# A change to a kernel

A Trainium2 kernel in raw Bass. Each change is traced through the code before it is run; then its result is given, and at the end why.

## The inputs

From the reference program:

~~~python
D_MODEL = 1024
BATCH = 1
SEQ = 256
DEPTH = 2
HEAD_DIM = 64
Q_BLOCK = 128
ROPE_THETA = 10000.0
NORM_EPS = 1e-6
A_HEADS = 8
A_KV_HEADS = 2
IDX_HEADS = 4
IDX_DIM = 64
DSA_TOPK = 256
B_HEADS = 8
B_KV_HEADS = 2
SWA_WINDOW = 128
C_HEADS = 8
C_KV_HEADS = 2
CMP_STRIDE = 16
CMP_LEN = 2 * CMP_STRIDE
CMP_HIDDEN = 128
SLC_BLOCK = 64
SLC_TOPN = 16
NSA_WINDOW = 512
D_HEADS = 8
Q_LORA = 256
KV_LORA = 128
NOPE_DIM = 64
ROPE_DIM = 32
V_DIM = 64
N_EVEN = (DEPTH + 1) // 2
N_ODD = DEPTH // 2
AB_SPLITS = (A_HEADS * HEAD_DIM, A_KV_HEADS * HEAD_DIM, A_KV_HEADS * HEAD_DIM, IDX_HEADS * IDX_DIM, IDX_DIM, IDX_HEADS, A_HEADS * HEAD_DIM, B_HEADS * HEAD_DIM, B_KV_HEADS * HEAD_DIM, B_KV_HEADS * HEAD_DIM, B_HEADS * HEAD_DIM)
AB_COLS = sum(AB_SPLITS)
AB_WIDTH = (A_HEADS + B_HEADS) * HEAD_DIM
CD_SPLITS = (C_HEADS * HEAD_DIM,) + (C_KV_HEADS * HEAD_DIM,) * 6 + (C_HEADS * 3, C_HEADS * HEAD_DIM, Q_LORA, KV_LORA, ROPE_DIM, D_HEADS * V_DIM)
DEPTH_2 = 1
N_MOD = 6
def setup_inputs(seed=0):
    out = dict(first_inputs(seed))
    for name, value in second_inputs(seed + 1).items():
        if name != "x":
            out[name + "_2"] = value
    return out
def setup_inputs(seed=0):
    import zlib
    import numpy as np
    out = dict(_drawn_inputs(seed))
    spreads = {}
    factors = {'a_qk_norm': 8.0,
     'a_kidx_norm': 3.982,
     'b_qk_norm': 8.0,
     'b_sinks': 64.0,
     'cd_norm': 4.69,
     'c_q_norm': 8.0,
     'c_k_norm': 8.0,
     'c_cmp_pe': 4.367,
     'd_q_lat_norm': 8.0,
     'd_kv_lat_norm': 7.853,
     'd_nope_norm': 8.0,
     'd_rope_norm': 8.0,
     'norm1_g_2': 40.739,
     'lambda_q1_2': 8.0,
     'lambda_k1_2': 8.0,
     'lambda_q2_2': 3.318,
     'lambda_k2_2': 8.0,
     'subln_g_2': 200.0,
     'pool_scale_2': 4.389,
     'norm2_g_2': 24.718,
     'b_router_group_2': 44.443,
     'b_router_expert_2': 48.363,
     'final_g_2': 25.505}
    for name, (base, spread) in spreads.items():
        noise = np.random.default_rng([zlib.crc32(name.encode()), seed]).standard_normal(out[name].shape)
        drawn = base * np.exp(spread * noise) if base else spread * noise
        out[name] = jnp.asarray(drawn.astype(out[name].dtype))
    for name, factor in factors.items():
        out[name] = (out[name] * factor).astype(out[name].dtype)
    return out
~~~

## The kernel

This version passes the check below. Parts that the changes do not touch are left out, as marked.

~~~python
import math
from contextlib import ExitStack
import numpy as np
import concourse.bass as bass
from concourse import mybir
P = 128
D = 1024
SEQ = 256
NT = SEQ // P
KD = D // P
HD = 64
NEG = -1.0e30
REMOVED = -3.0e38
EPS = 1e-6
TOPK_ROUNDS = min(256, SEQ // 4) // 8
N_CMP = SEQ // 16 - 1
NE = 32
FC = 4
CAP = 32
QUADS = NE // 4
SLOTS = 6
SLOT = 4096
# ... lines 23 to 34 left out
CD_AT = [sum(CD_WIDTHS[:c]) for c in range(6)]
def columns(order):
    at, out = 0, {}
    for name, _, n in order:
        out[name] = at
        at += n
    return out, at
AB, AB_N = columns(AB_ORDER)
CD, CD_N = columns(CD_ORDER)
CONST_SIZES = [("ident", P), ("before", P), ("iota", CAP), ("cos64", NT * 64), ("sin64", NT * 64), ("cos32", NT * 32),
# ... lines 45 to 50 left out
def offsets(sizes):
    at, out = 0, {}
    for name, n in sizes:
        out[name] = (at, n)
        at += n
    return out, at
# ... lines 57 to 64 left out
def build(nc, x, ab_w, ab_out_w, cd_w, cmp_w1, cmp_w2, uq_w, ukv_w, cd_out_w, ada_w, ada_b, in_w, pool_mt, pool_w,
# ... lines 66 to 69 left out
    with ctx:
        def sb(name, shape, dt=F32):
            return ctx.enter_context(nc.sbuf_tensor(name, shape, dt))
        made = {}
        stage_of, before_stage = {}, {}
        def stages(suffix, adds):
            at = 0
            for tag, n in adds:
                stage_of[tag + suffix], before_stage[tag + suffix] = "all" + suffix, at
                at += n
# ... lines 80 to 88 left out
        def upto(name, n):
            return sem(name), before_stage.get(name, 0) + n
        def sem(name):
            name = stage_of.get(name, name)
            if name not in made:
                made[name] = ctx.enter_context(nc.semaphore("s_" + name))
            return made[name]
        ring = [sb(f"ring{i}", [P, SLOT]) for i in range(SLOTS)]
        X = sb("X", [P, NT, D])
        hT = sb("hT", [P, KD, SEQ])
        Y = sb("Y", [P, NT, AB_N])
        MOD = sb("MOD", [P, 6, D])
# ... lines 101 to 109 left out
        st = sb("st", [P, 64])
        st2 = sb("st2", [P, 64])
        rs = sb("rs", [P, 64])
# ... lines 113 to 128 left out
        WT = sb("WT", [P, NT, NE])
        banks = ctx.enter_context(nc.psum_tensor("banks", [P, 8, 512], F32))
        bank = [banks[:, i, :] for i in range(8)]
        MK = sb("MK", [P, NT, NE])
        PM = sb("PM", [P, NT, NE])
# ... lines 134 to 143 left out
        ident = const("ident")
        scrA = PB[:, :, :].rearrange("p a n -> p (a n)")
        scrB = PTB[:, :, :, :].rearrange("p a b n -> p (a b n)")
        mod_flat = MOD[:, :, :].rearrange("p a n -> p (a n)")
# ... lines 148 to 161 left out
        qt_flat = QT[:, :, :].rearrange("p a n -> p (a n)")
        def part(a, n, k=1):
            return qt_flat[:, a:a + n].rearrange("p (k n) -> p k n", k=k)
        XG = part(0, 1024, KD)
        SIG = qt_flat[64:128, 2048:2304]
        HID = qt_flat[0:64, 2304:2560]
        HG = qt_flat[:, 2560:2688]
        ones = qt_flat[:, 2688:2816]
        YE = qt_flat[:, 2816:3840]
# ... lines 171 to 176 stand in the diff
        def add_cols(tag, w, total, some=None, k=KD):
            for c in range(*(some or (0, -(-total // 512)))):
                n = min(512, total - 512 * c)
                chunks.append((f"{tag}{c}", [(0, k * n, k, rows(w, k)[:, :, 512 * c:512 * c + n])],
                               (f"{tag}_mm", 2 * c + 2)))
        def add_piece(tag, w, at, widths, c):
            n = widths[c]
            chunks.append((f"{tag}{c}", [(0, KD * n, KD, rows(w, KD)[:, :, at[c]:at[c] + n])], (f"{tag}_mm", 2 * c + 2)))
# ... lines 185 to 194 left out
        half, first = KD // 2 * AB_WIDTHS[0], rows(ab_w, KD)[:, :, 0:AB_WIDTHS[0]]
# ... lines 196 to 231 left out
        def weights(name):
            return ring[index[name] % SLOTS]
# ... lines 234 to 239 left out
        def eslot(j):
            return (E0 + j) % SLOTS
# ... lines 242 to 248 left out
        def expert_weight(e, s, j):
            if isinstance(e, int) and e == 2 and j == 0:
                return lambda k: probs[:, 512 * k:512 * k + 512]
            if isinstance(e, int) and e == 2 and j == 1:
                return lambda k: MOD[:, 1 + k // 2, 512 * (k % 2):512 * (k % 2) + 512]
            n = SLOT // (KD if j < 2 else FC)
            return lambda k: ring[eslot(3 * s + j)][:, n * k:n * k + n]
        def expert_landed(eng, e, s, i, j):
# ... lines 257 to 261 left out
            slot = eslot(3 * s + j)
# ... lines 263 to 265 left out
        def last_quad(q):
            return isinstance(q, int) and q == QUADS - 1
        def expert_of(q, s):
            return q * 4 + s, last_quad(q) and s == 3
        def hidden_psum(q):
            return bank[3] if last_quad(q) else bank[2][:, 256:512]
        def gathered_weight(q, s, j):
# ... lines 273 to 275 left out
            if (e, j) == (2, 2):
                return lambda c: (X[:, 0, :], X[:, 1, :], SMB[:, KD:KD + D], extra[:, :])[c]
# ... lines 278 to 280 left out
            if (e, j) == (3, 1):
                home = {at + i: a[:, 512 * i:512 * i + 512] for at, n, a in up3_homes for i in range(n)}
                return lambda k: home[k]
            return expert_weight(e, e % 2, j)
        def gathered_landed(eng, q, s, j):
            slot = eslot(3 * (s % 2) + j)
            if (s, j) == (2, 0):
                eng.wait_ge(*upto("ahead0", q * 16 + 16))
                return
            if not first_quad(q):
                if (s, j) == (0, 0):
                    eng.wait_ge(*upto(f"slot{slot}", q * 16 + (loads_of[slot] + 16)))
                    return
                skipped = 0 if s % 2 == 1 and j == 2 else 1
                eng.wait_ge(*upto(f"slot{slot}", q * 32 + (loads_of[slot] + 16 * (s // 2 + 1 - skipped))))
                return
            e = s
            ahead = {(2, 1): ("ahead1", 16), (2, 2): ("ahead2", 48), (3, 0): ("ahead3", 32),
                     (3, 1): ("ahead4", 16 * len(up3_homes))}
            if (e, j) in ahead:
                eng.wait_ge(*upto(*ahead[e, j]))
                return
            eng.wait_ge(*upto(f"slot{slot}", loads_of[slot] + 16 * (e // 2 + 1)))
# ... lines 304 to 312 left out
        def _(sp):
            def load_x(t):
                sp.dma_start(X[:, t, :], x[t * P:(t + 1) * P, :]).then_inc(sem(f"ld_x{t}"), 16)
# ... lines 316 to 319 left out
            sp.dma_start(ring[0][:, off:off + n].rearrange("p (k n) -> p k n", k=k), src).then_inc(sem("ld_first"), 16)
            for i, (name, parts, _) in enumerate(chunks):
# ... lines 322 to 328 left out
                for off, n, k, src in parts:
                    dst = ring[i % SLOTS][:, off:off + n].rearrange("p (k n) -> p k n", k=k)
# ... lines 331 to 340 left out
            srcs = [lambda e: gate_w[bass.ds(e, 1), :, :].rearrange("e (p k) f -> p (e k) f", k=KD),
                    lambda e: up_w[bass.ds(e, 1), :, :].rearrange("e (p k) f -> p (e k) f", k=KD),
                    lambda e: down_w[bass.ds(e, 1), :, :].rearrange("e (p c) n -> p (e c) n", c=FC)]
            def load_expert(j, e):
                k = KD if j % 3 < 2 else FC
                sp.dma_start(ring[eslot(j)][:, :].rearrange("p (k n) -> p k n", k=k), srcs[j % 3](e))\
                  .then_inc(sem(f"slot{eslot(j)}"), 16)
# ... lines 348 to 350 left out
            for j in range(6):
                if j == 4:
# ... lines 353 to 358 left out
                    sp.dma_start(extra[:, :].unsqueeze(1), down2[:, 3:4, :]).then_inc(sem("ahead2"), 16)
                    sp.wait_ge(*upto("esub", 2))
                    sp.dma_start(SMB[:, KD:KD + D].unsqueeze(1), down2[:, 2:3, :]).then_inc(sem("ahead2"), 16)
                if j == 5:
                    sp.wait_ge(*upto("post", U0[4]))
                    for at, n, dst in up3_homes:
                        sp.dma_start(dst.rearrange("p (k n) -> p k n", k=n), up3[:, at:at + n, :]).then_inc(sem("ahead4"), 16)
# ... lines 366 to 370 left out
            def load_pairs(slot_free):
# ... lines 372 to 377 left out
                with sp.Fori(2, NE // 2 - 1) as i:
# ... lines 379 to 384 left out
                for j in (2, 3, 4, 5):
                    slot_free(j, NE - 4 + j // 3)
                    load_expert(j, NE - 2 + j // 3)
            def load_gathered(j, e, freed_by):
                sp.wait_ge(*upto("g_down" if j % 3 == 2 else "g_gu", freed_by + 1))
                if e % 4 == 2 and j % 3 == 0:
                    load_third_gate(e)
                else:
                    load_expert(j, e)
            def dense_free(j, e):
                if j % 3 < 2:
                    sp.wait_ge(*upto("gu_mm", e * FC + FC))
# ... lines 397 to 400 left out
            with sp.If(crowded == 0):
                sp.dma_start(hT_flat.rearrange("p (k n) -> p k n", k=4), gate3[:, 0:4, :]).then_inc(sem("ahead3"), 16)
                sp.wait_ge(*upto("x_in", 2))
                sp.dma_start(X[:, :, :], down2[:, 0:2, :]).then_inc(sem("ahead2"), 16)
                for j in range(3):
                    load_gathered(j, 4, 0)
                load_gathered(5, 3, 1)
                load_gathered(3, 5, 1)
# ... lines 409 to 427 stand in the diff
                for c in range(2):
                    sp.wait_ge(*upto("out", 2 * t + c + 1))
                    sp.dma_start(out[t * P:(t + 1) * P, 512 * c:512 * c + 512], X[:, t, 512 * c:512 * c + 512])\
                      .then_inc(sem("st"), 16)
            sp.wait_ge(*upto("st", 32 * NT))
# ... lines 433 to 439 left out
        def _(pool):
            pool.memset(mhalf[:, :], -0.5).then_inc(sem("half"), 1)
            pool.wait_ge(*upto("half", 1))
            for n, (name, a, k) in enumerate(ROOTS):
                r = N_CMP if name == "kc" else P
                pool.wait_ge(*upto("ms", n + 1))
                pool.tensor_tensor(rs[0:r, a:a + k], st2[0:r, a:a + k], mhalf[0:r, a:a + k], ALU.pow)\
                    .then_inc(sem("root"), 1)
                if name == "dh1":
                    for t in range(NT):
# ... lines 450 to 452 left out
                        pool.tensor_tensor(q3, q3, small("gain_dq").unsqueeze(1).to_broadcast([P, 8, 96]), ALU.mult)\
                            .then_inc(sem("l_gain"), 1)
                        pool.tensor_tensor(k3[:, :, 0:64], k3[:, :, 0:64],
                                           small("gain_dk").unsqueeze(1).to_broadcast([P, 8, 64]), ALU.mult)\
                            .then_inc(sem("l_gain"), 1)
        @block.scalar
        def _(act):
            def sumsq(src, dst, name, scratch):
                act.activation(scratch, src, ACT.Square, accum_out=dst).then_inc(sem(name), 1)
# ... lines 462 to 466 left out
            def last_squares(t, c):
                n = 2 * t + c
                act.wait_ge(*upto("wout_x", 2 * c + t + 1))
                act.activation(part((1024, 1536, 2816, 3328)[n], 512)[:, 0, :], X[:, t, 512 * c:512 * c + 512], ACT.Square, scale=1.0 / 32,
                               accum_out=st[:, n:n + 1]).then_inc(sem("moe_ss"), 1)
            def turned_rows(tag, t, col=None):
                act.wait_ge(*upto(tag + "_T", 2 * t + 1))
                ts = slice(t * P, (t + 1) * P)
# ... lines 475 to 495 left out
            def squares_of_x(name, t, at=0):
                sumsq(X[:, t, :], st[:, at + t:at + t + 1], name + "_ss", Y[:, t, D:2 * D])
# ... lines 498 to 511 left out
            def evac_PT(u):
# ... lines 513 to 517 left out
                act.activation(PTB[:, u % 2, 0:nb, :], banks[:, b:b + nb, :], ACT.Copy).then_inc(sem("ptA"), 1)
# ... lines 519 to 538 left out
            def token_root(t):
                return rs[:, 60 + t:61 + t]
            act.wait_ge(*upto("ld_s", 16))
            act.activation(cs[:, 1, :], small("c_col"), ACT.Silu).then_inc(sem("c_e"), 1)
            def take(tag, at, widths, c, t, b, how=ACT.Copy, scale=1.0):
                act.wait_ge(*upto(tag + "_mm", 2 * c + t + 1))
                act.activation(Y[:, t, at[c]:at[c] + widths[c]], bank[b][:, 0:widths[c]], how, scale=scale)\
# ... lines 546 to 552 left out
            for t in range(NT):
                act.wait_ge(*upto("abin_mm", t + 1))
                act.activation(scrA[:, 512 + 64 * t:576 + 64 * t], bank[t][:, AB["ki"]:AB["ki"] + 64], ACT.Square,
                               scale=token_root(t), accum_out=st[:, 32 * t:32 * t + 1])
# ... lines 557 to 574 left out
            act.wait_ge(*upto("ms", ROOT["abk1"]))
# ... lines 576 to 603 left out
            def sum_squares(t, i, src, squares):
                act.activation(squares, src, ACT.Square, accum_out=st[:, 8 * t + i:8 * t + i + 1])
# ... lines 606 to 609 left out
            for t in range(NT):
                act.wait_ge(*upto("cdin_mm", t + 3))
                at = CD_AT[1]
                sum_squares(t, 1, bank[t][:, CD["ckv"] - at:CD["ckv"] - at + 128], qt_flat[:, 3072 + 128 * t:3200 + 128 * t])
                sum_squares(t, 2, bank[t][:, CD["kr"] - at:CD["kr"] - at + 32], qt_flat[:, 3328 + 32 * t:3360 + 32 * t])
                act.activation(scrA[:, 256 * t:256 * t + 256], bank[t][:, CD["ks"] - at:CD["ks"] - at + 256], ACT.Square)\
# ... lines 616 to 626 left out
            act.activation(hcT[:, 32:160].rearrange("p (g r n) -> p g r n", g=2, r=4),
                           bank[6][:, 32:64].rearrange("p (g n) -> p g n", g=2).unsqueeze(2).to_broadcast([P, 2, 4, 16]),
# ... lines 629 to 723 left out
            def silu_gates(e, first=False):
                for c in range(FC):
                    act.wait_ge(*upto("gu_mm", e * FC + (c + 1)))
                    if c == 0 and not first:
                        act.wait_ge(*upto("hid", e * FC))
# ... lines 729 to 739 left out
            def take_hidden(e):
# ... lines 741 to 743 left out
                act.activation(HG, hidden_psum(e // 4)[:, 0:128], ACT.Copy).then_inc(sem("g_hc"), 1)
            act.wait_ge(*upto("flag", 1))
            crowded = act.value_load(crowd[0:1, 0:1], min_val=0, max_val=1)
            with act.If(crowded == 0):
                for e in range(NE):
                    gathered_silu(e)
                    take_hidden(e)
# ... lines 751 to 759 stand in the diff
                    silu_gates(e)
                for t in range(NT):
                    act.wait_ge(*upto("res", t + 1))
                    squares_of_x("fin", t)
        @block.vector
        def _(v):
            count = {}
            def go(ins, name):
                ins.then_inc(sem(name), 1)
                count[name] = count.get(name, 0) + 1
# ... lines 770 to 773 left out
            def means(k, scale, rws=P, a=0, eps=EPS):
                go(v.tensor_scalar(st2[0:rws, a:a + k], st[0:rws, a:a + k], scale, eps, ALU.mult, ALU.add), "ms")
            def rooted():
                roots[0] += 1
                v.wait_ge(*upto("root", roots[0]))
            def root(k, scale, rws=P):
                means(k, scale, rws)
                rooted()
# ... lines 782 to 795 left out
            def scale_x(name, t, rows_=None):
                v.wait_ge(*upto(name + "_ss", t + 1))
                means(1, 1.0 / D, a=t)
                rooted()
                if rows_ is None:
                    go(v.tensor_scalar(Y[:, t, 0:D], X[:, t, :], rs[:, t:t + 1], None, ALU.mult), name + "_xn")
                else:
                    go(v.scalar_tensor_tensor(out=Y[:, t, 0:D], in0=Y[:, t, 0:D], scalar=rs[:, t:t + 1],
                                              in1=MOD[:, rows_[1], :], op0=ALU.mult, op1=ALU.add), name + "_xn")
            def add_x(tag, j, gate=None, scale=None):
                product = part(0, 512)[:, 0, :] if tag == "wout" else tmp[:, :]
                c, t = j // 2, j % 2
                cols = slice(512 * c, 512 * c + 512)
                v.wait_ge(*upto(tag + "_mm", j + 1))
                src = bank[j % 4][:, :]
                if gate is not None:
                    link(v.tensor_tensor(product, src, MOD[:, gate, cols], ALU.mult))
                    src = product
                link(v.tensor_tensor(X[:, t, cols], X[:, t, cols], src, ALU.add), tag + "_x")
                if scale is not None:
                    link(v.tensor_tensor(Y[:, t, cols], X[:, t, cols], MOD[:, scale, cols], ALU.mult))
# ... lines 817 to 832 left out
            def bc_heads(ap, n, d=HD, rws=P):
                return ap.unsqueeze(1).to_broadcast([rws, n, d])
            def bc_dim(ap, n, d=HD, rws=P):
                return ap.unsqueeze(2).to_broadcast([rws, n, d])
            def rope(z, n, cos, sin, dim, a, b, last, rws=P):
# ... lines 838 to 841 left out
                if last:
                    go(v.tensor_tensor(z, a, b, ALU.add), last)
# ... lines 844 to 848 left out
            def max_unit(u):
# ... lines 850 to 852 left out
                o = slice(4 * u, 4 * u + 4)
                scale = 96 ** -0.5 if kind == "D" else 0.125
                b = 2 * (u % 2)
                link(v.tensor_reduce(mx[:, o].rearrange("p (g r) -> p g r", g=2),
                                     banks[:, b:b + 2, 0:2 * K].rearrange("p g (r k) -> p g r k", r=2), AX.X, ALU.max))
# ... lines 858 to 866 left out
            def post(u):
                kind, g, t = ALL_UNITS[u]
                o = slice(4 * u, 4 * u + 4)
# ... lines 870 to 875 left out
                if kind in "SW":
# ... lines 877 to 931 left out
            def ada(c):
                v.wait_ge(*upto("ada_s", c + 1))
                v.wait_ge(*upto("ld_b", 16 if c < 7 else 32 if c < 10 else 48))
                cols = mod_flat[:, 512 * c:512 * c + 512]
                link(v.tensor_tensor(cols, cols, ada_bank(c)[:, :], ALU.add), "ada_v")
            def expert_rows(u):
                if u == U0[3] + 3:
                    arrived(v, "pool")
                    link(v.scalar_tensor_tensor(out=MOD[:, 4, :], in0=MOD[:, 4, :], scalar=1.0,
                                                in1=weights("pool")[:, 2560:2560 + D], op0=ALU.add, op1=ALU.mult),
                         "G_rows")
            def latent_sums(t):
                v.wait_ge(*upto("d_sq", 2 * t + 2))
                sq = Dsq[:, t, 0:768].rearrange("p (h d) -> p h d", h=8)
                s0 = st[:, 24 * t:24 * t + 24]
                go(v.tensor_reduce(s0[:, 0:8], sq[:, :, 0:64], AX.X, ALU.add), "dve")
                link(v.tensor_reduce(s0[:, 8:16], sq[:, :, 64:96], AX.X, ALU.add))
                go(v.tensor_reduce(s0[:, 16:24], heads(Dsq[:, t, 768:1280], 8), AX.X, ALU.add), "dve")
                link(v.tensor_scalar(s0[:, 8:16], s0[:, 8:16], 2.0, None, ALU.mult))
                means(24, 1.0 / HD, a=24 * t)
# ... lines 952 to 1028 left out
            def queries(c, t):
                v.wait_ge(*upto("ab_sq", 2 * c + t + 1))
                a, at = 32 * t + (5, 13)[c - 2], (1024, 0)[c - 2] + 512 * t
# ... lines 1032 to 1117 left out
                go(v.tensor_scalar(m0[:, 3:7], s0[:, 3:7], 1.0 / HD, EPS, ALU.mult, ALU.add), "ms")
# ... lines 1119 to 1201 left out
            def compressed_shift(t):
                s0 = st[:, 24 * t:24 * t + 24]
                v.wait_ge(*upto("c_score", t + 1))
                pc = tmp[:, 128 * t:128 * t + 128].rearrange("p (h n) -> p h n", h=8)
                late = C[:, cm + 16 * t:cm + 16 * t + N_CMP].unsqueeze(1).unsqueeze(1).to_broadcast([P, 2, 4, N_CMP])
# ... lines 1207 to 1209 left out
                link(v.tensor_reduce(s0[:, 0:8], pc[:, :, 0:N_CMP], AX.X, ALU.max))
# ... lines 1211 to 1213 left out
            def compressed_sums(t):
                s0 = st[:, 24 * t:24 * t + 24]
# ... lines 1216 to 1220 left out
                link(v.tensor_reduce(s0[:, 8:16], pc[:, :, 0:N_CMP], AX.X, ALU.add))
# ... lines 1222 to 1225 left out
            def compressed_outputs():
                for t in range(NT):
                    compressed_sums(t)
                for t in range(NT):
                    v.wait_ge(*upto("c_pv", t + 1))
                    link(v.tensor_tensor(heads(Y[:, t, 0:512], 8), heads(bank[6 - t][:, :], 8),
                                         bc_dim(st[:, 24 * t + 16:24 * t + 24], 8), ALU.mult), "c_done")
# ... lines 1233 to 1253 left out
            link(v.scalar_tensor_tensor(out=MOD[:, 1, :], in0=MOD[:, 1, :], scalar=1.0, in1=weights("rows")[:, 0:D],
# ... lines 1255 to 1267 left out
            link(v.tensor_scalar(MOD[:, 0, :], weights("rows")[:, D:2 * D], math.sqrt(D), None, ALU.mult), "final_row")
# ... lines 1269 to 1301 left out
            def last_norm(t):
                v.wait_ge(*upto("moe_ss", 3 + t))
                go(v.tensor_scalar(st2[:, t:t + 1], st[:, 2 * t:2 * t + 1], st[:, 2 * t + 1:2 * t + 2], EPS, ALU.add, ALU.add), "ms")
                rooted()
                go(v.scalar_tensor_tensor(out=Y[:, t, 0:D], in0=Y[:, t, 0:D], scalar=rs[:, t:t + 1],
                                          in1=MOD[:, 3, :], op0=ALU.mult, op1=ALU.add), "moe_xn")
            def choose_experts(t):
# ... lines 1309 to 1314 left out
                link(v.tensor_reduce(best_group[:, 0:1], groups, AX.X, ALU.max))
                link(v.match_replace(rt[:, t, 3, 0:8], best_group, rt[:, t, 1, 0:8], REMOVED))
                link(v.tensor_scalar(rt[:, t, 3, 8:12], rt[:, t, 3, 0:4], 0.5 * REMOVED, NEG, ALU.is_gt, ALU.mult))
                link(v.tensor_tensor(by_group, by_group, rt[:, t, 3, 8:12].unsqueeze(2).to_broadcast([P, 4, 8]), ALU.add))
# ... lines 1319 to 1323 left out
            def place(t):
                v.wait_ge(*upto("place", t + 1))
                link(v.tensor_tensor(PM[:, t, :], PM[:, t, :], bank[2][:, NE * t:NE * t + NE], ALU.add))
                v.tensor_tensor(SEL[:, t, :].rearrange("p (s n) -> p s n", s=4),
                                const("iota").unsqueeze(1).to_broadcast([P, 4, CAP]),
                                PM[:, t, 0:4].unsqueeze(2).to_broadcast([P, 4, CAP]), ALU.is_equal).then_inc(sem("g_sel"), 1)
            def weights_of_experts():
# ... lines 1331 to 1333 left out
                link(v.tensor_reduce(rt[:, :, 4, 10], WT[:, :, :], AX.X, ALU.add))
                link(v.tensor_tensor(total, total, rt[:, :, 4, 0:1], ALU.mult))
                link(v.reciprocal(inverse, total))
                link(v.tensor_tensor(WT[:, :, :], WT[:, :, :], inverse.to_broadcast([P, NT, NE]), ALU.mult))
# ... lines 1338 to 1347 left out
            def add_experts(t):
                v.wait_ge(*upto("gated", 2 * t + 2))
                v.tensor_tensor(X[:, t, :], X[:, t, :], yacc[t], ALU.add).then_inc(sem("res"), 1)
            def dense_experts():
# ... lines 1352 to 1355 left out
                with v.Fori(0, NE) as e:
                    for c in range(FC):
                        v.wait_ge(*upto("hid_e", e * FC + (c + 1)))
# ... lines 1359 to 1365 left out
                v.wait_ge(*upto("acc", 4 * NE))
            def quad(a, q):
                return a[:, :, 4 * q:4 * q + 4].unsqueeze(3).to_broadcast([P, NT, 4, CAP])
            def by_expert(a):
                return a.rearrange("p t (s n) -> p t s n", s=4)
            def select(q):
                v.wait_ge(*upto("g_x", 2 * q))
                v.wait_ge(*upto("g_sw", q))
                v.tensor_tensor(by_expert(SEL), iota.unsqueeze(1).unsqueeze(1).to_broadcast([P, NT, 4, CAP]), quad(PM, q),
                                ALU.is_equal).then_inc(sem("g_sel"), 1)
            def spread(q):
# ... lines 1377 to 1379 left out
                v.tensor_tensor(by_expert(SW), by_expert(SEL), quad(WT, q), ALU.mult).then_inc(sem("g_sw"), 1)
            def hidden(e):
                v.wait_ge(*upto("g_sig", e + 1))
                if e > 0:
                    v.wait_ge(*upto("g_ht", e))
                v.tensor_tensor(HID, SIG, bank[1][64:128, 0:256], ALU.mult).then_inc(sem("g_hid"), 1)
            def outputs(e):
                s = e % 4
                v.wait_ge(*upto("g_down", e + 1))
                if s == 0 and e > 0:
                    v.wait_ge(*upto("g_add", e // 4))
                for c in range(4):
                    ins = v.tensor_tensor(YE[CAP * s:CAP * s + CAP, 256 * c:256 * c + 256], bank[2][CAP * c:CAP * c + CAP, 0:256],
                                          MOD[CAP * s:CAP * s + CAP, 5, 256 * c:256 * c + 256], ALU.mult)
                ins.then_inc(sem("g_ye"), 1)
            def turned(q):
# ... lines 1396 to 1402 stand in the diff
            v.wait_ge(*upto("g_x", 2))
            go(v.tensor_copy(XG[:, 4:8, :], bank[3][:, :].rearrange("p (k n) -> p k n", k=4)), "g_xv")
            weights_of_experts()
            spread(0)
            v.wait_ge(*upto("flag", 1))
            crowded = v.value_load(crowd[0:1, 0:1], min_val=0, max_val=1)
# ... lines 1409 to 1433 stand in the diff
                    for c in range(2):
                        cols = slice(512 * c, 512 * c + 512)
                        v.tensor_tensor(yacc[t][:, cols], yacc[t][:, cols], MOD[:, 5, cols], ALU.mult)\
                         .then_inc(sem("gated"), 1)
                    add_experts(t)
                roots[0] -= NT
                for t in range(NT):
                    v.wait_ge(*upto("fin_ss", t + 1))
                    means(1, 1.0, a=t, eps=D * EPS)
                    rooted()
                    v.scalar_tensor_tensor(out=X[:, t, :], in0=X[:, t, :], scalar=rs[:, t:t + 1], in1=MOD[:, 0, :],
                                           op0=ALU.mult, op1=ALU.mult).then_inc(sem("out"), 2)
        @block.tensor
        def _(pe):
            def transposes(tag, srcs, before=lambda j: None):
                for j, pieces in enumerate(srcs):
# ... lines 1450 to 1452 left out
                    at = 0
                    for src in pieces:
# ... lines 1455 to 1457 left out
                        ins = pe.transpose(bank[4 + j % 4][0:n, at:at + P], src, ident)
                        at += P
                    ins.then_inc(sem(tag + "_T"), 1)
            def turn_rows(tag, base, t, rows_=Y):
                for half in range(2):
                    for k in range(4):
                        a = base + 4 * half + k
                        ins = pe.transpose(bank[4 + 2 * t + half][:, k * P:(k + 1) * P], rows_[:, t, a:base + D:KD], ident)
# ... lines 1466 to 1496 left out
            def score_unit(u):
# ... lines 1498 to 1501 left out
                ts = slice(t * P, (t + 1) * P)
                for h in (0, 2, 1, 3):
# ... lines 1504 to 1506 left out
                    elif kind == "E":
                        r = slice(64 * (h // 2), 64 * (h // 2) + 64)
                        lhs, rhs = QT[r, 2 * g + h % 2, ts], QT[r, 4 + 2 * g + h % 2, 0:K]
                    else:
                        q, k = {"A": (0, 8), "B": (4, 9), "S": (0, 4), "W": (0, 5)}[kind]
                        r = slice(64 * (h // 2), 64 * (h // 2) + 64)
# ... lines 1513 to 1516 left out
                for i in range(2 if kind != "E" else 0):
# ... lines 1518 to 1524 left out
                    ins = pe.matmul(dst, identb[:, :], mask.unsqueeze(1).to_broadcast([P, 2, mask.shape[1]]),
                                    start=False, stop=True)
                ins.then_inc(sem("score"), 1)
            def value(kind, g, h, kb):
# ... lines 1529 to 1531 left out
                if kind in "SW":
# ... lines 1533 to 1539 left out
            def turn_unit(u):
# ... lines 1541 to 1546 left out
                for kb in range(nb):
                    for h in range(4):
                        ins = pe.transpose(bank[b + kb][:, h * P:(h + 1) * P],
                                           PB[:, u % 2, h * K + kb * P:h * K + kb * P + P], ident)
# ... lines 1551 to 1614 left out
            def turn_into(b, srcs, name):
                for i, src in enumerate(srcs):
                    ins = pe.transpose(bank[b][:, P * i:P * i + P], src, ident)
# ... lines 1618 to 1706 left out
            for l in range(0, 32, 2):
                half = l // 16
                for odd in range(2):
                    for i in range(2):
                        r, o = slice(64 * i, 64 * i + 64), 64 * i + 32 * odd
# ... lines 1712 to 1738 left out
            def latent_queries(out, t, cols):
                for k in range(2):
                    ins = pe.matmul(out, QT[:, 10 + k, t * P:(t + 1) * P], uq[:, k, cols], start=(k == 0), stop=(k == 1))
                return ins
            latent_queries(bank[7][:, :], 0, slice(0, 512)).then_inc(sem("uq_mm"), 1)
            pe.wait_ge(*upto("d_a", 2))
            latent_queries(bank[2][:, 0:256], 0, slice(512, 768))
            latent_queries(bank[2][:, 256:512], 1, slice(512, 768)).then_inc(sem("uq_mm"), 1)
            pe.wait_ge(*upto("d_a", 4))
            latent_queries(bank[3][:, :], 1, slice(0, 512)).then_inc(sem("uq_mm"), 1)
            project_cd(3, 0, 0)
            pe.wait_ge(*upto("kc", 1))
            pe.transpose(bank[6][:, 256:256 + N_CMP], kcv[0:N_CMP, 0, :], ident[0:N_CMP, 0:N_CMP])\
# ... lines 1752 to 1770 left out
            def compressed():
                pe.wait_ge(*upto("vc_own", 1))
                for t in range(NT):
                    pe.wait_ge(*upto("c_exp", t + 1))
                    pe.transpose(bank[4 + t][:, 0:P], tmp[:, P * t:P * t + P], ident).then_inc(sem("c_T"), 1)
# ... lines 1776 to 1842 left out
            project("wout", D, third_outputs)
            def turn_last(t):
                pe.wait_ge(*upto("moe_xn", t + 1))
                for half in range(2):
                    for k in range(4):
                        ins = pe.transpose(bank[half][:, k * P:(k + 1) * P], Y[:, t, 4 * half + k:D:KD], ident)
                    ins.then_inc(sem("mx_T"), 1)
            def keep_residual(t, c):
                pe.wait_ge(*upto("wout_x", 3 + t))
                return pe.matmul(bank[4 + 2 * t + c][:, :], ident, X[:, t, 512 * c:512 * c + 512], start=True, stop=False)
            def route(t):
                rows_copied("mx", t)
                pe.wait_ge(*upto("ld_r", 16))
                router = RW[:, :, :].rearrange("p k n -> p (k n)")
                for k in (2, 0, 1, 3, 4, 5, 6, 7):
                    more = 36 * min(k, 2)
                    ins = pe.matmul(bank[2 + t][:, 72 - more:108], hT[:, k, t * P:(t + 1) * P],
                                    router[:, 36 * k - more:36 * k + 36], start=(k == 2), stop=(k == KD - 1))
                ins.then_inc(sem("route_mm"), 1)
# ... lines 1862 to 1867 left out
            def expert(e, s, i, first):
# ... lines 1869 to 1871 left out
                for c in range(FC):
                    if not first:
                        pe.wait_ge(*upto("hid", e * FC + (c - 3)))
                    for w, a in ((wg, 0), (wu, SEQ)):
                        for k in range(KD):
                            ins = pe.matmul(bank[c][:, a:a + SEQ], w(k)[:, c:512:FC], hT[:, k, :],
# ... lines 1878 to 1882 left out
                for c in range(FC):
                    pe.wait_ge(*upto("hid", e * FC + (c + 1)))
                    for j in range(4):
                        ins = pe.matmul(bank[4 + j][:, :], hid[:, c, (j // 2) * P:(j // 2 + 1) * P],
                                        wd(c)[:, 512 * (j % 2):512 * (j % 2) + 512],
                                        start=(c == 0), stop=(c == FC - 1))
                ins.then_inc(sem("down_mm"), 1)
            before = const("before")
            def place_first():
                pe.wait_ge(*upto("mk", 1))
                pe.matmul(bank[2][:, 0:NE], before, MK[:, 0, :], start=True, stop=True).then_inc(sem("place"), 1)
            def count_first():
                pe.wait_ge(*upto("ones", 2))
                pe.wait_ge(*upto("g_sel", 1))
                pe.matmul(bank[2][:, NE:2 * NE], ones, MK[:, 0, :], start=True, stop=False)
                pe.matmul(bank[2][:, 2 * NE:3 * NE], ones, MK[:, 0, :], start=False, stop=False)
            def place_second():
                pe.wait_ge(*upto("mk", 2))
                pe.matmul(bank[2][:, NE:2 * NE], before, MK[:, 1, :], start=False, stop=False)
                pe.matmul(bank[2][:, 2 * NE:3 * NE], ones, MK[:, 1, :], start=False, stop=True).then_inc(sem("place"), 1)
# ... lines 1903 to 1911 left out
            def gate_up(q, s):
                e, last = expert_of(q, s)
                if s == 0:
                    pe.wait_ge(*upto("g_xc", q * 2 + 1))
                if not (first_quad(q) and s == 0):
                    pe.wait_ge(*upto("g_hid", e))
                wg, wu = gathered_weight(q, s, 0), gathered_weight(q, s, 1)
                def strip(k, j):
                    wk = (wg, wu)[j // 2](k).rearrange("p (f c) -> p f c", c=FC)
                    return pe.matmul(bank[1][CAP * j:CAP * j + CAP, 0:256], XG[:, k, CAP * s:CAP * s + CAP],
                                     wk[:, :, 2 * (j % 2):2 * (j % 2) + 2], start=(k == 0), stop=(k == KD - 1))
                gathered_landed(pe, q, s, 0)
                if last:
                    for k in range(KD):
                        for j in range(2):
                            strip(k, j)
                    gathered_landed(pe, q, s, 1)
                    for k in range(KD):
                        for j in range(2, 4):
                            ins = strip(k, j)
                else:
                    gathered_landed(pe, q, s, 1)
                    for k in range(KD):
                        if first_quad(q) and s == 0 and k == 4:
                            pe.wait_ge(*upto("g_xv", 1))
                        for j in range(4):
                            ins = strip(k, j)
                ins.then_inc(sem("g_gu"), 1)
            def turn_hidden(q, s):
                e, last = expert_of(q, s)
                pe.wait_ge(*upto("g_hid", e + 1))
                if last_quad(q):
                    pe.wait_ge(*upto("g_hc", e))
                elif not (first_quad(q) and s == 0):
                    pe.wait_ge(*upto("g_ye", e))
                for j in range(2):
                    ins = pe.matmul(hidden_psum(q)[:, 64 * j:64 * j + 64], HID[:, j:256:2], ident[0:64, 0:64],
                                    start=True, stop=True)
# ... lines 1950 to 1984 stand in the diff
                for half in range(2):
                    if t == 0 and half == 1:
                        pe.wait_ge(*upto("logits", 2))
                    for k in range(4):
                        ins = pe.matmul(bank[3 * half][:, P * k:P * k + P], Y[:, t, 4 * half + k:D:KD], SEL[:, t, :],
                                        start=(t == 0 and k == 0), stop=(t == NT - 1 and k == 3))
                    if t == NT - 1:
# ... lines 1992 to 1999 stand in the diff
                        turn_spread(q)
# ... lines 2001 to 2009 stand in the diff
            gather_first(0)
            place_second()
            keep_residual(1, 1).then_inc(sem("x_in"), 1)
            gather_first(1)
            pe.wait_ge(*upto("flag", 1))
            crowded = pe.value_load(crowd[0:1, 0:1], min_val=0, max_val=1)
            with pe.If(crowded == 0):
                four_experts(0)
# ... lines 2018 to 2024 stand in the diff
                for b in range(4, 8):
                    pe.matmul(bank[b][:, :], identb[:, :], zerob[:, :], start=False, stop=True)
                expert(0, 0, 0, True)
                expert(1, 1, 0, False)
                expert(2, 0, 1, False)
                expert(3, 1, 1, False)
                with pe.Fori(2, NE // 2) as i:
                    for s in range(2):
                        expert(i * 2 + s, s, i, False)
def shape_constants():
# ... lines 2035 to 2043 left out
    c = {"ident": np.eye(P, dtype=f), "rank": np.broadcast_to(8.0 - np.arange(8), (P, 8))}
# ... lines 2045 to 2056 left out
    c["iota"] = np.broadcast_to(np.arange(CAP), (P, CAP))
# ... lines 2058 to 2118 left out
~~~

## The check

Each version is built for the chip and then run in the instruction-level simulator with its race detector on. The run must end, and the outputs must be finite and agree with the reference within bounds. A version can fail by a data race, a semaphore race, a deadlock, NaN or inf, wrong values, a read of memory that it has not written, or a refusal by the build. The simulator fills memory that was never written with NaN and refuses most reads of bytes that still belong to an earlier tile. The race detector takes semaphore waits and drains, with what follows from them, as order. Queue order serves between TensorE's matmuls and transposes, except in the row-tile case below; on another engine it does not order a compute instruction's write after an earlier compute instruction's read, whatever the distance. It also counts as data races, when nothing orders them, two engines on one PSUM bank and 32-partition quadrant, reads included; two matmuls from different row tiles of one tiling mode into one bank and quadrant; and two Pool instructions in which different Q7 cores both read or both write the same 16 partitions, the cores being counted from each operand's start partition. A wait on an engine's compute instruction covers its earlier compute instructions. Most reads of SBUF or PSUM bytes last written under another tensor's name are refused, padding included.

## Change 1, to the kernel above

~~~diff
--- before.py
+++ after.py
@@ -171,6 +171,8 @@
         def spare(a):
             return Y[:, 0, 2048 + a:2304 + a].rearrange("p (t n) -> p t n", t=NT)
         SEL, SW, SWT = spare(0), spare(256), spare(512)
+        gate_strips, last_out = [MOD[:, 1, 256 * i:256 * i + 256].rearrange("p (h n) -> p h n", h=2) for i in range(2)]
+        last_spread, last_spreadT = [MOD[:, 2, 256 * i:256 * i + 256].rearrange("p (t n) -> p t n", t=NT) for i in range(2)]
         chunks = []
         def rows(w, k):
             return w.rearrange("(p k) n -> p k n", k=k)
@@ -409,19 +411,15 @@
                 load_gathered(4, 5, 1)
                 load_gathered(0, 6, 2)
                 load_gathered(5, 5, 3)
-                for e in range(6, NE - 2):
-                    for j in range(1 if e == 6 else 0, 3):
+                for e in range(6, NE):
+                    for j in range(1 if e == 6 else 0, 2 if e == NE - 1 else 3):
                         once_in_four = e % 2 == 0 and j == 0
                         load_gathered(3 * (e % 2) + j, e, e - 4 if once_in_four else e - 2)
-                for e in (NE - 2, NE - 1):
-                    for j in range(2):
-                        load_gathered(3 * (e % 2) + j, e, e - 4 if e % 2 == 0 and j == 0 else e - 2)
-                load_gathered(2, NE - 2, NE - 4)
                 sp.wait_ge(*upto("g_down", NE - 2))
                 down = srcs[2](NE - 1)
                 for half in range(2):
-                    sp.dma_start(ring[eslot(5)][:, 2048 * half:2048 * half + 2048].rearrange("p (k n) -> p k n", k=2),
-                                 down[:, 2 * half:2 * half + 2, :]).then_inc(sem(f"last_down{half}"), 16)
+                    sp.dma_start(ring[eslot(5)][:, 2048 * half:2048 * half + 2048].rearrange("p (k n) -> p k n", k=FC),
+                                 down[:, :, 512 * half:512 * half + 512]).then_inc(sem(f"last_down{half}"), 16)
             with sp.Else():
                 load_pairs(dense_free)
             for t in range(NT):
@@ -751,9 +749,11 @@
                     if e % 4 == 3 and e // 4 + 1 < QUADS:
                         for half in range(2):
                             take_tokens(e // 4 + 1, half)
-                for b in range(4):
-                    act.wait_ge(*upto("sums", b + 1))
-                    sumsq(bank[4 + b][:, :], st[:, b:b + 1], "sum_ss", Y[:, b // 2, D + 512 * (b % 2):D + 512 * (b % 2) + 512])
+                for n in range(4):
+                    half, t = n // 2, n % 2
+                    b = 2 * t + half
+                    act.wait_ge(*upto("sums", n + 1))
+                    sumsq(bank[4 + b][:, :], st[:, b:b + 1], "sum_ss", Y[:, t, D + 512 * half:D + 512 * half + 512])
             with act.Else():
                 silu_gates(0, True)
                 with act.Fori(1, NE) as e:
@@ -1396,7 +1396,24 @@
                 v.wait_ge(*upto("g_swt", q + 1))
                 if q > 0:
                     v.wait_ge(*upto("g_add", q))
+                if last_quad(q):
+                    v.tensor_copy(last_spreadT, bank[0][:, 256:512].rearrange("p (t n) -> p t n", t=NT))
                 v.tensor_copy(SWT, bank[0][:, 0:256].rearrange("p (t n) -> p t n", t=NT)).then_inc(sem("g_swc"), 1)
+            def spread_last():
+                v.wait_ge(*upto("g_sw", QUADS))
+                v.tensor_copy(by_expert(last_spread), SW[:, :, 3 * CAP:4 * CAP].unsqueeze(2).to_broadcast([P, NT, 4, CAP]))\
+                 .then_inc(sem("g_swr"), 1)
+                for n in range(4):
+                    strip = slice(CAP * n, CAP * n + CAP)
+                    ins = v.tensor_copy(gate_strips[strip, :, :],
+                                        MOD[strip, 5, :].rearrange("p (h s n) -> p s h n", h=2, s=4)[:, n, :, :])
+                ins.then_inc(sem("g_strips"), 1)
+            def outputs_last(half):
+                v.wait_ge(*upto("g_last", half + 1))
+                if half == 0:
+                    v.wait_ge(*upto("g_strips", 1))
+                v.tensor_tensor(last_out[:, half, :], bank[half][:, 0:P], gate_strips[:, half, :], ALU.mult)\
+                 .then_inc(sem("g_yl"), 1)
             link(v.tensor_reduce(st[:, 0:1], bank[2][:, 2 * NE:3 * NE], AX.X, ALU.max))
             go(v.tensor_scalar(crowd[:, :], st[:, 0:1], CAP + 0.5, None, ALU.is_gt), "flag")
             go(v.tensor_scalar(rt[:, :, 4, 8:10], rt[:, :, 1, 8:25:16], -1.0, None, ALU.mult), "r_n")
@@ -1409,25 +1426,34 @@
             with v.If(crowded == 0):
                 for e in range(NE):
                     q = e // 4
-                    if e < NE - 1:
-                        hidden(e)
-                    if e == NE - 2:
-                        hidden(NE - 1)
+                    hidden(e)
                     if e % 4 == 0:
                         turned(q)
                         if q + 1 < QUADS:
                             select(q + 1)
                             spread(q + 1)
-                    outputs(e)
-                for t in range(NT):
-                    o = slice(2 * t, 2 * t + 1)
-                    v.wait_ge(*upto("sum_ss", 2 * t + 2))
-                    go(v.tensor_scalar(st2[:, t:t + 1], st[:, o], st[:, 2 * t + 1:2 * t + 2], D * EPS, ALU.add, ALU.add), "ms")
-                    rooted()
-                    for c in range(2):
-                        cols = slice(512 * c, 512 * c + 512)
-                        v.scalar_tensor_tensor(out=X[:, t, cols], in0=bank[4 + 2 * t + c][:, :], scalar=rs[:, t:t + 1],
-                                               in1=MOD[:, 0, cols], op0=ALU.mult, op1=ALU.mult).then_inc(sem("out"), 1)
+                        if q + 1 == QUADS - 1:
+                            spread_last()
+                    if e < NE - 1:
+                        outputs(e)
+                for half in range(2):
+                    outputs_last(half)
+                def final_mean(t):
+                    v.wait_ge(*upto("sum_ss", t + 3))
+                    go(v.tensor_scalar(st2[:, t:t + 1], st[:, 2 * t:2 * t + 1], st[:, 2 * t + 1:2 * t + 2], D * EPS,
+                                       ALU.add, ALU.add), "ms")
+                def final_rows(t, c):
+                    cols = slice(512 * c, 512 * c + 512)
+                    v.scalar_tensor_tensor(out=X[:, t, cols], in0=bank[4 + 2 * t + c][:, :], scalar=rs[:, t:t + 1],
+                                           in1=MOD[:, 0, cols], op0=ALU.mult, op1=ALU.mult).then_inc(sem("out"), 1)
+                final_mean(0)
+                rooted()
+                final_rows(0, 0)
+                final_mean(1)
+                final_rows(0, 1)
+                rooted()
+                final_rows(1, 0)
+                final_rows(1, 1)
             with v.Else():
                 dense_experts()
                 for t in range(NT):
@@ -1950,35 +1976,55 @@
                 ins.then_inc(sem("g_ht"), 1)
             def down(q, s):
                 e, last = expert_of(q, s)
-                if not last:
-                    gathered_landed(pe, q, s, 2)
+                gathered_landed(pe, q, s, 2)
                 pe.wait_ge(*upto("g_hc", e + 1))
                 if last_quad(q):
                     pe.wait_ge(*upto("g_ye", e))
                 wd = gathered_weight(q, s, 2)
                 for c in range(FC):
-                    if last and c % 2 == 0:
-                        pe.wait_ge(*upto(f"last_down{c // 2}", 16))
                     a = 64 * (c % 2) + CAP * (c // 2)
                     for n in range(4):
                         ins = pe.matmul(bank[2][CAP * n:CAP * n + CAP, 0:256], HG[:, a:a + CAP],
                                         wd(c)[:, 256 * n:256 * n + 256], start=(c == 0), stop=(c == FC - 1))
                 ins.then_inc(sem("g_down"), 1)
+            def down_last(half):
+                if half == 0:
+                    pe.wait_ge(*upto("g_hc", NE))
+                pe.wait_ge(*upto(f"last_down{half}", 16))
+                for c in range(FC):
+                    a = 64 * (c % 2) + CAP * (c // 2)
+                    at = 2048 * half + 512 * c
+                    for n in range(4):
+                        ins = pe.matmul(bank[half][CAP * n:CAP * n + CAP, 0:P], HG[:, a:a + CAP],
+                                        ring[eslot(5)][:, at + P * n:at + P * n + P], start=(c == 0), stop=(c == FC - 1))
+                ins.then_inc(sem("g_last"), 1)
+            def add_last(half):
+                pe.wait_ge(*upto("g_yl", half + 1))
+                for t in range(NT):
+                    for n in range(4):
+                        strip = slice(CAP * n, CAP * n + CAP)
+                        ins = pe.matmul(bank[4 + 2 * t + half][:, P * n:P * n + P], last_spreadT[strip, t, :],
+                                        last_out[strip, half, :], start=False, stop=True, tile_position=(CAP * n, 0))
+                    ins.then_inc(sem("sums"), 1)
             def turn_spread(q):
                 pe.wait_ge(*upto("g_sw", q + 1))
                 pe.wait_ge(*upto("g_xc", q * 2 + 1))
                 for t in range(NT):
                     ins = pe.transpose(bank[0][:, P * t:P * t + P], SW[:, t, :], ident)
+                if last_quad(q):
+                    pe.wait_ge(*upto("g_swr", 1))
+                    for t in range(NT):
+                        ins = pe.transpose(bank[0][:, 2 * P + P * t:3 * P + P * t], last_spread[:, t, :], ident)
                 ins.then_inc(sem("g_swt"), 1)
-            def add_outputs(q, last=False):
+            def add_outputs(q):
+                experts = 3 if last_quad(q) else 4
+                some = slice(0, CAP * experts)
                 pe.wait_ge(*upto("g_swc", q + 1))
-                pe.wait_ge(*upto("g_ye", q * 4 + 4))
+                pe.wait_ge(*upto("g_ye", q * 4 + experts))
                 for j in range(4):
-                    ins = pe.matmul(bank[4 + j][:, :], SWT[:, j // 2, :], YE[:, 512 * (j % 2):512 * (j % 2) + 512],
-                                    start=False, stop=last)
-                    if last:
-                        ins.then_inc(sem("sums"), 1)
-                if not last:
+                    ins = pe.matmul(bank[4 + j][:, :], SWT[some, j // 2, :], YE[some, 512 * (j % 2):512 * (j % 2) + 512],
+                                    start=False, stop=False)
+                if not last_quad(q):
                     ins.then_inc(sem("g_add"), 1)
             def gather_first(t):
                 pe.wait_ge(*upto("g_sel", t + 1))
@@ -1992,8 +2038,9 @@
                         ins.then_inc(sem("g_x"), 1)
             def four_experts(q):
                 for s in range(4):
-                    if not (last_quad(q) and s == 3):
-                        gate_up(q, s)
+                    if last_quad(q) and s == 3:
+                        add_outputs(q)
+                    gate_up(q, s)
                     if s == 0:
                         if not first_quad(q):
                             add_outputs(q - 1)
@@ -2001,9 +2048,8 @@
                     elif s < 3 and not last_quad(q):
                         gather(q + 1, s - 1)
                     turn_hidden(q, s)
-                    if last_quad(q) and s == 2:
-                        gate_up(q, 3)
-                    down(q, s)
+                    if not (last_quad(q) and s == 3):
+                        down(q, s)
             place_first()
             route(1)
             count_first()
@@ -2018,7 +2064,10 @@
                 with pe.Fori(1, QUADS - 1) as q:
                     four_experts(q)
                 four_experts(QUADS - 1)
-                add_outputs(QUADS - 1, last=True)
+                down_last(0)
+                down_last(1)
+                add_last(0)
+                add_last(1)
             with pe.Else():
                 pe.wait_ge(*upto("g_xc", 1))
                 pe.wait_ge(*upto("g_xv", 1))
~~~

### Trace

1. Hunks in order.
 - Aliases: `gate_strips` and `last_out` take MOD row 1, columns 0:256 and 256:512; `last_spread` and `last_spreadT` take the same columns of MOD row 2.
 - SP: the loads for experts 30 and 31 join the loop, and the last down weight is cut by columns.
 - ACT: `sums` is consumed in the order half, then token tile.
 - Vector helpers: `turned` gains a copy; `spread_last` (`g_swr`, `g_strips`) and `outputs_last` (`g_last`, `g_yl`) are new.
 - Vector main loop: `hidden` and `outputs` reordered, final rows interleaved.
 - PE: `down_last` on banks 0 and 1, `add_last` on banks 4 to 7, `turn_spread` with two more transposes, `add_outputs` on three experts for quad 7.
 - PE order: `four_experts` and the tail changed.

2. Do the MOD aliases overwrite something live? Expert 2's up weight uses `MOD[:, 1 + k // 2, ...]`, rows 1 to 4, read by expert 2's `gate_up`. `spread_last` runs at e = 24, after `hidden(24)`, whose `g_sig` wait follows a far later gate matmul. Row 3 was read in `last_norm`, earlier still. The gate source is row 5, untouched. All the new accesses carry the name MOD, and each alias is written before its read. No clash in the printed lines.

3. SP loads. Old order: gates and ups of 30 and 31, then down 30. New order: e = 30 with j 0, 1, 2, then e = 31 with j 0, 1. Down 30 waits `g_down` 29, which down(28) raises. It precedes the load of gate 31, whose own wait is `g_gu` 30. Neither needs expert 31, so nothing cycles. The last down load waits `g_down` 30, so down(29) has finished with slot 5. Each half has shape [128, 4, 512] on both sides, 2048 columns.

4. PE and Vector order in quad 7. PE: gate_up(28), add_outputs(6), turn and down for 28, 29 and 30, then add_outputs(7), gate_up(31), turn_hidden(31). `add_outputs(7)` waits `g_swc` 8, raised by `turned(7)` at e = 28, and `g_ye` 31. `outputs(30)` supplies 31 after `g_down` 31, which down(30) raises before. Vector then reaches `hidden(31)`, which needs gate_up(31). `gate_up(31)` waits `g_hid` 31, given by `hidden(30)`. No cycle. The unprinted lines of `take_hidden` could wait on `g_down`; the printed code gives it 31 increments, enough for a wait that protects HG from down(30).

5. `turn_spread(7)` waits `g_sw` 8, `g_xc` 15, then `g_swr` 1. Vector at e = 24 runs `select(7)`, `spread(7)`, `spread_last()`, all before it needs `g_swt` 8. Bank 0 columns 0:256 hold the usual transposes and 256:512 the new ones. `turned(7)` copies both, and the final copy signals `g_swc`. A wait on that increment covers the earlier copy.

6. Arithmetic of the last expert. `last_spread[:, t, 32n + slot]` repeats expert 31's strip four times; after the transpose, partitions 32n to 32n+31 hold the same slots for tokens. `down_last` puts output columns 512·half + 128n to +127 at partitions 32n to 32n+31 of bank `half`. The gate rearrange `(h s n)`, with 2·4·128 = 1024, gives the same columns. `add_last` sends strip n to columns 128n. The mapping agrees.

7. Are banks 0 and 1 free? Bank 0 was last read by `turned(7)`; `g_swc` 8 was awaited in `add_outputs(7)`. Bank 1 is read by `hidden(31)`, and `turn_hidden` waits `g_hid` 32; `hidden` itself waits the ACT `g_sig`. Within `down_last` each quadrant's group starts with c = 0 and covers its own 32 partitions. The column tiles touch disjoint quadrants, and all use the full 128-row contraction. Free.

8. The weight is `ring[eslot(5)][:, at + P*n ...]` with at = 2048·half + 512·c. Half 1, c = 3, n = 3 ends at 2048 + 1536 + 512 = 4096, the slot end. `last_down{half}` at 16 guards each half.

9. `add_last` by hand, half = 0, t = 0. The output is `bank[4 + 2*t + half][:, P*n:P*n+P]`: bank 4, all 128 partitions, columns 0:128, 128:256, 256:384, 384:512. The operands are `last_spreadT[strip, t, :]` and `last_out[strip, half, :]` with strips 0:32, 32:64, 64:96, 96:128, so K = 32 and M = 128, at `tile_position=(CAP*n, 0)`, giving row tiles 0, 32, 64 and 96. Do four row tiles of one mode write one bank at once? All four target bank 4 and every quadrant. The only wait is `g_yl` before the loops; the only increment comes after n = 3. Between n = 0 and n = 1 there is neither a wait nor a drain.

10. Does queue order or the disjoint columns close this? The Trainium skill, page "PSUM — Partial Sum Buffer", states that different row tiles may not access one PSUM bank at the same time and that software must synchronise them; measured row-tile pairs in one bank and quadrant collided. It guards by bank and quadrant, not by address, so separate columns do not help. The page "TensorE: Matmul & The Clock Gate" says row-tiled matmuls start about 4 ns apart, so these 128-column ones overlap. In-order completion does not keep their writing apart. The check names this pair as a data race, and queue order does not serve across row tiles. The same happens in banks 6, 5 and 7.

11. The tail after it. ACT visits banks 4, 6, 5, 7 and `sums` rises in that order. `final_mean(0)` waits `sum_ss` 3, covering banks 4, 6 and 5; `final_mean(1)` waits 4. Statistics land at st columns b = 2t + half, read as pairs. This part is in order, and all `start=False` adds keep their earlier bits.

12. Weighing. The routing, column mapping, slot reuse and semaphore counts hold in the printed lines. The fault of step 9 lies in the non-crowded branch, which the drawn inputs most likely take, and exists on every schedule there. Builder acceptance of the 96-row contraction and the 32-row tiles is not contradicted by anything printed. The forecast is a data race in PSUM between the row tiles of `add_last`.

Verdict before the run: it fails with a data race (chance of passing: 6 in 100).

### Result

The version failed with a data race.

~~~text
PsumBankConflict: PSUM bank conflict (core 0): PE WRITE(banks) and the earlier PE WRITE(banks) both use PSUM bank 4, partitions 0-31, and nothing orders them: the earlier instruction is PE instruction #2949 and engine PE is only synchronized with PE instructions through #2932. PSUM collision: two Tensor Engine matmuls from different row tiles (stationary operands at SBUF partitions 0 and 32, tiling mode 32x128) write the same PSUM bank quadrant (partitions 0-127 and 0-127) without ordering. The PE array runs different row tiles of one tiling mode concurrently; on trn2 this is NRT error 1004 (PSUM_COLLISION) at 4 or more fp32 columns per matmul and silently wrong sums at 1-2 columns.
Prior Instruction I-5436 :  PE Matmult wait:S[s_g_yl]>=1 out=[dt.float32@banks_set+2048:[[4096, 128], [1, 128]]] in=[dt.float32@MOD_set+1280:[[6144, 32], [1, 128]], dt.float32@MOD_set+2304:[[6144, 32], [1, 128]]] start_tensor_calc=False stop_tensor_calc=True tile_size=(32, 128) tile_position=(0, 0) 
Current Instruction I-5437 :  PE Matmult out=[dt.float32@banks_set+2176:[[4096, 128], [1, 128]]] in=[dt.float32@MOD_set+197888:[[6144, 32], [1, 128]], dt.float32@MOD_set+198912:[[6144, 32], [1, 128]]] start_tensor_calc=False stop_tensor_calc=True tile_size=(32, 128) tile_position=(32, 0) 
~~~

## Trying a fix

Step 9 found this fault. I-5436 and I-5437 are strips n = 0 and n = 1 of `add_last(0)` at t = 0: row tiles 0 and 32, both into bank 4. A repair can order each strip's matmul after the previous strip's completion, in all four banks.

~~~diff
--- before.py
+++ after.py
@@ -2001,10 +2001,15 @@
             def add_last(half):
                 pe.wait_ge(*upto("g_yl", half + 1))
-                for t in range(NT):
-                    for n in range(4):
-                        strip = slice(CAP * n, CAP * n + CAP)
+                for n in range(4):
+                    strip = slice(CAP * n, CAP * n + CAP)
+                    if n > 0:
+                        pe.wait_ge(*upto("g_row_tile", 3 * half + n))
+                    for t in range(NT):
                         ins = pe.matmul(bank[4 + 2 * t + half][:, P * n:P * n + P], last_spreadT[strip, t, :],
                                         last_out[strip, half, :], start=False, stop=True, tile_position=(CAP * n, 0))
-                    ins.then_inc(sem("sums"), 1)
+                        if n == 3:
+                            ins.then_inc(sem("sums"), 1)
+                    if n < 3:
+                        ins.then_inc(sem("g_row_tile"), 1)
             def turn_spread(q):
                 pe.wait_ge(*upto("g_sw", q + 1))
~~~

Each strip writes two different banks from one row tile, and the next strip waits for the completion of both matmuls. Counts run 1 to 3 for half 0 and 4 to 6 for half 1; the halves use different banks. `sums` still rises in the order of banks 4, 6, 5, 7, each time on its bank's last strip. Risks are the one extra semaphore, and a fault in the final rows or the MOD aliases that the collision hid. The printed counts speak against one. Chance of passing: 84 in 100.

The patched version stopped with an error in the simulator.

~~~text
RuntimeError: I-5439: start=False matmul into banks outside an open accumulation group in that PSUM bank (none started, already stopped, or the data belongs to another group): missing start=True?
~~~

### A second try, on top of the first

The run shows that the row-tile collision is gone and that another fault, hidden behind it, now shows. The message says that I-5439 adds with `start=False` where no accumulation group is open. `add_outputs(7)` leaves banks 4 to 7 open with `stop=False`. In `add_last`, strip n = 0 then carries `stop=True` and ends the group of its bank, so the add of strip n = 1, most likely I-5439, finds it closed, although its columns differ. The change itself put `stop=True` on every strip. The bank must stay open through strips 0 to 2 and be closed once by strip 3, whose matmul also raises `sums` for the reader. `gather_first` and `place_second` likewise close a bank of several column ranges with one last stop.

~~~diff
--- before.py
+++ after.py
@@ -2007,5 +2007,6 @@
                     for t in range(NT):
                         ins = pe.matmul(bank[4 + 2 * t + half][:, P * n:P * n + P], last_spreadT[strip, t, :],
-                                        last_out[strip, half, :], start=False, stop=True, tile_position=(CAP * n, 0))
+                                        last_out[strip, half, :], start=False, stop=(n == 3),
+                                        tile_position=(CAP * n, 0))
                         if n == 3:
                             ins.then_inc(sem("sums"), 1)
~~~

Each of banks 4 to 7 now gets exactly one stop, on strip 3, after its other three strips have completed, and ACT reads it only after the matching `sums`. All earlier adds find the group open. What remains is that the check might want a stop on every column range, which `gather_first` speaks against, or a fault in the final rows that has not been reached yet. Neither seems likely. Chance of passing: 88 in 100.

The patched version passed the check.

The pass confirms both parts: waits on `g_row_tile` between strips and one stop per bank, on the last strip. The patched version was not run on a chip. It cures the collision and gives up the overlap of the four row tiles in each half. Each wait also covers the other bank's matmul of the previous strip. The stop was not tested without the waits.

## Why change 1 failed

The deciding rule stands in the check and on the Trainium skill's page "PSUM — Partial Sum Buffer": different row tiles of one mode may not access one bank and quadrant together. Before the change, `add_outputs(QUADS - 1, last=True)` added all four experts in one matmul per bank over all 128 rows, so row tiles never met there.

The second fault has its own rule in the simulator: in this kernel a matmul with `start=False` needs an open accumulation group in its bank, and one `stop=True` ends that group for every column range in the quadrants that the matmul writes. Other quadrants keep their groups: `down` and `down_last` stop each of their four quadrants with its own matmul at c = 3. The old code stopped each bank once, on its only last matmul.

A chip would be harmed by the first fault: the same page measured error 1004 at 4 or more fp32 columns per matmul, and each here has 128. It also measured no observable effect of the last-matmul flag, so the second fault is one of the simulator's group rule. The second try therefore only satisfies that check, and the waits of the first try are what cures the fault that a chip would meet.

The trace in hindsight. The forecast was right. Step 9 decided it by running `half` 0, `t` 0 by hand, and step 10 named the rule that the message then states. The alias offsets agree with the message: +1280 is row 1 column 256 (`last_out`) and +2304 is row 2 column 256 (`last_spreadT`). Step 4 touched left-out lines of `take_hidden`, and offered a possible wait on `g_down` as a guess; the verdict did not rest on it. Step 12's doubt about the build is settled: the instructions reached the checker with `tile_size=(32, 128)`, and the patched version passed with the 96-row contraction in place. The trace did not follow the `stop=True` on every strip, which the first try's run brought out. Step 11 looked only at the bits, which does not meet the simulator's group rule. The extension to banks 6, 5 and 7 follows from the same loop but was not shown by a message, since the first run stopped at bank 4.

To carry over. When a change splits a contraction into strips with different row tile positions, list the PSUM bank and quadrants of each matmul. For any two from different row tiles of one tiling mode, require different banks, different quadrants, or a wait on the earlier matmul's completion or an explicit drain between them. Separate columns of one bank and quadrant do not suffice. Then check that, where several column ranges of one bank and quadrant are added with `start=False` in one group, only the last matmul of that group carries the stop.
